# A change to a kernel

A Trainium2 kernel in raw Bass. Each change is traced through the code before it is run; then its result is given, and at the end why.

## The inputs

From the reference program:

~~~python
D_MODEL = 1024
BATCH = 1
SEQ = 256
DEPTH = 2
N_MIXERS = 2
DN_HEADS = 8
DN_HEAD_DIM = 128
DN_DIM = DN_HEADS * DN_HEAD_DIM
DN_CONV = 4
DN_CHUNK = 64
DN_IN = 4 * DN_DIM + 2 * DN_HEADS
MB_HEADS = 8
MB_HEAD_DIM = D_MODEL // MB_HEADS
MB_DIM = MB_HEADS * MB_HEAD_DIM
MB_BLOCK = 256
MB_TOPK = 3
MB_QCHUNK = 16
D_FF = 4 * D_MODEL
RMS_EPS = 1e-6
N_DN_LAYERS = (DEPTH + 1) // 2
N_MB_LAYERS = DEPTH // 2
DEPTH_2 = 1
CHUNK = 64
Q_BLOCK = 128
MEM_LEN = 256
HEAD_DIM = 64
BR_W = 512
N_BRANCH = 4
A_HEADS = BR_W // (2 * HEAD_DIM)
F_HEADS = BR_W // HEAD_DIM
CONV_W = BR_W
CONV_K = 31
SC_W = BR_W
SC_K = 3
IN_COLS = 3 * BR_W + (3 * BR_W + F_HEADS) + 2 * CONV_W + 3 * SC_W
X_HEADS = 4
X_HEAD_DIM = 128
X_W = X_HEADS * X_HEAD_DIM
D_FF_2 = 2816
FFN_K = 3
EPS = 1e-6
_drawn_inputs = setup_inputs
def setup_inputs(seed=0):
    out = dict(first_inputs(seed))
    for name, value in second_inputs(seed + 1).items():
        if name != "x":
            out[name + "_2"] = value
    return out
def setup_inputs(seed=0):
    import zlib
    import numpy as np
    out = dict(_drawn_inputs(seed))
    spreads = {}
    factors = {'dn_out_norm_g': 3.51,
     'b_fgt_2': 33.992,
     'lam_q1_2': 7.963,
     'lam_k1_2': 5.698,
     'lam_k2_2': 5.034,
     'diff_norm_2': 2.888,
     'b_glu_2': 8.0,
     'conv_dw_b_2': 4.078,
     'conv_ln_g_2': 2.929,
     'conv_ln_b_2': 8.0,
     'b_gate_2': 8.0,
     'ffn_dw_b_2': 3.634,
     'mlp_norm_g': 2.805}
    for name, (base, spread) in spreads.items():
        noise = np.random.default_rng([zlib.crc32(name.encode()), seed]).standard_normal(out[name].shape)
        drawn = base * np.exp(spread * noise) if base else spread * noise
        out[name] = __import__('jax').numpy.asarray(drawn.astype(out[name].dtype))
    for name, factor in factors.items():
        out[name] = (out[name] * factor).astype(out[name].dtype)
    return out
~~~

## The kernel

This version passes the check below. Parts that the changes do not touch are left out, as marked.

~~~python
from contextlib import ExitStack
import concourse.bass as bass
from concourse import mybir
F32 = mybir.dt.float32
F32R = mybir.dt.float32r
I32 = mybir.dt.int32
ALU = mybir.AluOpType
ACT = mybir.ActivationFunctionType
AX = mybir.AxisListType.X
P = 128
T = 256
NT = T // P
D = 1024
KT = D // P
RING = 4
RAW = 2
AHEAD = 3
UNIT = 2048
# ... lines 19 to 21 left out
    def __init__(self, sem, value, step=0):
        self.sem, self.value, self.step = sem, value, step
        self.done = (sem, value)
# ... lines 25 to 28 left out
        self.sem, self.count = sem, 0
    def next(self):
        self.count += 1
        return Mark(self.sem, self.count)
# ... lines 33 to 39 left out
    def __init__(self, bank, n, step=0):
        self.bank, self.n, self.step, self.ps = bank, n, step, bank.ps
        self.filled, self.freed = bank.filled, bank.freed
        self.done = (bank.freed, n + 1)
# ... lines 44 to 47 left out
        self.ps, self.filled, self.freed, self.count = ps, filled, freed, 0
    def use(self):
        self.count += 1
        return Use(self, self.count - 1)
# ... lines 52 to 57 left out
        self.sem, self.n = sem, 0
# ... lines 59 to 61 left out
class Part:
    def __init__(self, pe=None, act=None, dve=None, pool=None, acc=None, ready=None, parts=None,
                 uba=None, uss=None, squares=None, on_d=None, y=None, pe_cum=None, dve_cum=None,
                 uc=None, last=None):
        self.pe, self.act, self.dve, self.pool = pe, act, dve, pool
        self.acc, self.ready, self.parts = acc, ready, parts
        self.uba, self.uss, self.squares, self.on_d, self.y = uba, uss, squares, on_d, y
        self.pe_cum, self.dve_cum, self.uc, self.last = pe_cum, dve_cum, uc, last
class Block:
    def __init__(self, U, use=None, dst=None, tokens=False, scale=1.0, uses=None):
        self.U, self.use, self.dst, self.tokens, self.scale, self.uses = U, use, dst, tokens, scale, uses
class Norm:
    def __init__(self, act_tile, dve_before, dve_after, pool_tile, g, pe=None, act_parts=None, dve_parts=None,
                 parts=None, ready=None):
# ... lines 76 to 78 left out
        self.parts, self.ready = parts, ready
# ... lines 80 to 82 left out
        self.e, self.diff, self.ready = e, diff, ready
        self.scores, self.turn, self.values, self.turn_y = scores, turn, values, turn_y
        self.exp, self.turned, self.squares, self.y_hi = exp, turned, squares, y_hi
        self.max, self.normalise, self.scaled, self.y_lo = max, normalise, scaled, y_lo
        self.root = root
def build(nc, A, out):
    ctx = ExitStack()
    with ctx:
# ... lines 91 to 95 left out
        whi = sb("whi", [P, RING, UNIT], F32R)
        wlo = sb("wlo", [P, RING, UNIT], F32R)
        xhi = sb("xhi", [P, KT, T], F32R)
        xlo = sb("xlo", [P, KT, T], F32R)
        hhi = sb("hhi", [P, 2, 2, T], F32R)
        hlo = sb("hlo", [P, 2, 2, T], F32R)
# ... lines 102 to 114 left out
        smo = sb("smo", [P, 64])
# ... lines 116 to 121 left out
        bhi = sb("bhi", [P, 16, T], F32R)
        blo = sb("blo", [P, 16, T], F32R)
# ... lines 124 to 127 left out
        G, O = banks[:4], banks[4:]
        raw_in = [sem(f"raw_in{s}") for s in range(RAW)]
        hi_ready, lo_ready, unit_begun = sem("hi_ready"), sem("lo_ready"), sem("unit_begun")
# ... lines 131 to 147 left out
        a2d = Signal(sem("a2d"))
        d2a = Signal(sem("d2a"))
        d2p = Signal(sem("d2p"))
# ... lines 151 to 157 left out
        def f32(ap):
            return ap.bitcast(F32)
# ... lines 160 to 163 left out
        def features(W, col, row=0):
            if isinstance(col, int):
                return W[row:row + D, col:col + 256].rearrange("(k p) n -> p k n", p=P)
            return W[row:row + D, bass.ds(col, 256)].rearrange("(k p) n -> p k n", p=P)
# ... lines 168 to 171 left out
        def unit(src):
            stream.append(("unit", state["U"], src))
            state["U"] += 1
            return state["U"] - 1
        def unit_loop(iterations, srcs):
            assert len(srcs) % RING == 0
            stream.append(("loop", state["U"], iterations, srcs))
            U = state["U"]
# ... lines 180 to 183 left out
        def load(sp, U, src, n=0, i=0):
            s = U % RAW
            if U >= RAW:
                sp.wait_ge(lo_ready, at_unit(U - RAW + 1, n, i))
# ... lines 188 to 191 left out
        def split_hi(act, U, n=0, i=0):
            V = U + AHEAD
            if not n and V >= total_units:
                return
            s = V % RING
            r = V % RAW
            act.wait_ge(raw_in[r], 16 * (V // RAW + 1) + (16 * (n // RAW) * i if n else 0))
            if V >= RING:
                act.wait_ge(unit_begun, at_unit(V - RING + 2, n, i))
            nc.scalar.activation(whi[:, s, :], raw[:, r, :], ACT.Copy).then_inc(hi_ready, 1)
        def split_lo(dve, U, n=0, i=0):
            V = U + AHEAD
            if not n and V >= total_units:
                return
            s = V % RING
            dve.wait_ge(hi_ready, at_unit(V + 1, n, i))
            nc.vector.tensor_tensor(wlo[:, s, :], raw[:, V % RAW, :], f32(whi[:, s, :]),
                                    ALU.subtract).then_inc(lo_ready, 1)
        def mm3(pe, o, shi, slo, mhi, mlo, first, last, begins_unit=False):
            ins = pe.matmul(o, shi, mhi, start=first, stop=False, skip_group_check=True)
            if begins_unit:
                ins.then_inc(unit_begun, 1)
            pe.matmul(o, shi, mlo, start=False, stop=False, skip_group_check=True)
            return pe.matmul(o, slo, mhi, start=False, stop=last, skip_group_check=True)
        psum_ss = sb("psum_ss", [P, 4])
        sm_hi, sm_lo = Signal(sem("sm_hi")), Signal(sem("sm_lo"))
        def wview(w, s, k):
            return w[:, s, :].rearrange("p (k n) -> p k n", k=k)
        def gemm_features(pe, U, use, ahi, alo, n=0, i=0, kts=KT, wk0=0, begins=True):
            s = U % RING
            pe.wait_ge(lo_ready, at_unit(U + 1, n, i))
            if use.n: pe.wait_ge(use.freed, use.at(i))
            wh, wl = wview(whi, s, KT), wview(wlo, s, KT)
            for f in range(2):
                for k in range(kts):
                    fs = slice(f * P, (f + 1) * P)
                    ins = mm3(pe, use.ps[:, f * T:(f + 1) * T], wh[:, wk0 + k, fs], wl[:, wk0 + k, fs],
# ... lines 229 to 234 stand in the diff
            if use.n: pe.wait_ge(use.freed, use.n)
            wh, wl = wview(whi, s, KT), wview(wlo, s, KT)
            for t in range(NT):
                for k in range(KT):
                    ts = slice(t * P, (t + 1) * P)
                    ins = mm3(pe, use.ps[:, t * T:(t + 1) * T], ahi[:, k, ts], alo[:, k, ts],
                              wh[:, k, :], wl[:, k, :], t == 0 and k == 0, t == 1 and k == KT - 1,
                              t == 0 and k == 0)
            ins.then_inc(use.filled, 1)
        def gemm_rows(pe, U, uses, ahi, alo, first=False, last=False, n=0, i=0):
            s = U % RING
            pe.wait_ge(lo_ready, at_unit(U + 1, n, i))
            wh, wl = wview(whi, s, 2), wview(wlo, s, 2)
            order = [(k, t) for t in range(NT) for k in range(2)] if last else \
                [(k, t) for k in range(2) for t in range(NT)]
            for k, t in order:
                ts = slice(t * P, (t + 1) * P)
                for c in range(2):
                    cs = slice(c * 512, (c + 1) * 512)
                    use = uses[2 * t + c]
                    if first and k == 0 and use.n:
                        pe.wait_ge(use.freed, use.n)
                    ins = mm3(pe, use.ps[:, :], ahi[:, k, ts], alo[:, k, ts], wh[:, k, cs],
                              wl[:, k, cs], first and k == 0, last and k == 1,
                              k == 0 and t == 0 and c == 0)
                    if last and k == 1:
                        ins.then_inc(use.filled, 1)
# ... lines 262 to 277 left out
        convw = fc[:, 0:96].rearrange("p (j k) -> p j k", j=4)
# ... lines 279 to 282 left out
        diff_g, dn_gn = fc[:, 336:337], fc[:, 337:338]
# ... lines 284 to 324 left out
        def load_gain(pool, g):
            if g < len(gains):
                if g >= 2:
                    pool.wait_ge(gain_marks[g - 2].sem, gain_marks[g - 2].value)
                pool.dma_start(gain[:, g % 2, :], gains[g].broadcast_to((P, D))).then_inc(gain_in[g % 2], 16)
# ... lines 330 to 349 left out
        def transposed_norm(src, g_ap, src_ready, dst_hi, dst_lo):
# ... lines 351 to 381 left out
            def act_parts(act):
                for q in range(4):
                    act.wait_ge(uses[q].filled, uses[q].n + 1)
                    nc.scalar.activation(part(dst_hi, q), ps4(q), ACT.Copy).then_inc(hi[q].sem, 1)
# ... lines 386 to 395 left out
        def add_rows(uses):
            def dve_tile(dve, t):
                for c in range(2):
                    use = uses[2 * t + c]
                    dve.wait_ge(use.filled, use.n + 1)
                    hs = h[:, t, c * 512:(c + 1) * 512]
                    nc.vector.tensor_tensor(hs, use.ps[:, :], hs, ALU.add).then_inc(use.freed, 1)
            return Norm(None, dve_tile, None, None, None, ready=lambda t: uses[2 * t + 1].done)
        def add_normed_rows(uses, g_ap):
# ... lines 405 to 436 left out
            return Norm(act_tile, dve_before, dve_after, lambda pool, t: pool_root(pool, r, t), g,
                        ready=lambda t: marks[t].done)
        def norm_in_place(src_ready, g_ap):
# ... lines 440 to 453 left out
            return Norm(act_tile, lambda dve, t: dve_mean_square(dve, r, t), dve_after, lambda pool, t: pool_root(pool, r, t), g,
                        ready=lambda t: marks[t].done)
# ... lines 456 to 480 left out
        def mlp(up, down, norm):
# ... lines 482 to 492 left out
            acc = [b.use() for b in O]
# ... lines 494 to 500 left out
            def dve_a(dve, U, p_, use, hi_, f_, lo_, n=0, i=0):
# ... lines 502 to 506 left out
                nc.vector.tensor_tensor(hlo[:, p_].rearrange("p k n -> p (k n)"), hid_q[:, p_, :],
                                                   f32(hhi[:, p_].rearrange("p k n -> p (k n)")), ALU.subtract).then_inc(lo_.sem, 1)
            def pe_f(pe):
# ... lines 510 to 523 left out
            def act_f(act):
# ... lines 525 to 533 left out
            def dve_f(dve):
# ... lines 535 to 545 left out
        qkv = extra[:, 96:96 + 6144].rearrange("p (f t) -> p f t", f=24)
        zt = common[:, 0:2048].rearrange("p (f t) -> p f t", f=8)
# ... lines 548 to 565 left out
        nbk, nbek, kdec = (sm[:, 208 + 16 * j:224 + 16 * j].rearrange("p (t n) -> p t n", t=2) for j in range(3))
        sso, fo = (smo[:, 16 * j:16 * j + 16].rearrange("p (t n) -> p t n", t=2) for j in range(2))
# ... lines 568 to 575 stand in the diff
            def pe_in(pe):
                wait_parts(pe, norm)
                pe.wait_ge(sm_lo.sem, sm_lo.value)
                for t in range(NT):
                    for k in range(KT):
                        ts = slice(t * P, (t + 1) * P)
# ... lines 582 to 614 stand in the diff
                            ft = 2 * u + f
                            sh = 3 - j
                            if j < 2:
                                dve.wait_ge(dve_self.sem, dve_self.n - 1)
                            ins = nc.vector.scalar_tensor_tensor(
                                qkv[:, ft, sh:T], uses[u].ps[:, f * T:(f + 1) * T - sh],
                                convw[:, j, ft:ft + 1], qkv[:, ft, sh:T], ALU.mult, ALU.add)
# ... lines 622 to 625 left out
            def pool_in(pool):
                for u in range(8):
                    pool.wait_ge(silus[u].sem, silus[u].value)
# ... lines 629 to 635 stand in the diff
            z_d, u_d = d2a.next(), d2a.next()
            g_d = d2t.next()
            ugc, ugl = O[2].use(), O[3].use()
            gc_a, kl_a = a2d.next(), a2d.next()
            def pe_s(pe):
                pe.wait_ge(squares[7].sem, squares[7].value)
                if uss.n: pe.wait_ge(uss.freed, uss.n)
                for x in range(2):
                    for t in range(NT):
                        for hd in range(HN):
                            c = 16 * x + 8 * t + hd
                            ins = pe.matmul(uss.ps[:, c:c + 1], sq[:, 8 * x + hd, t * P:(t + 1) * P],
# ... lines 648 to 653 stand in the diff
                if ugl.n: pe.wait_ge(ugl.freed, ugl.n)
                pe.matmul(ugl.ps[:, 0:8], ones[:, :], sm[:, 48:56], start=True, stop=True).then_inc(ugl.filled, 1)
            def act_s(act):
# ... lines 657 to 659 left out
                nc.scalar.activation(tmp[0], ba[:, :, 0:8], ACT.Exp, scale=-1.0).then_inc(e1.sem, 1)
                act.wait_ge(z_d.sem, z_d.value)
                nc.scalar.activation(tmp[2], tmp[2], ACT.Exp, scale=-1.0).then_inc(e2.sem, 1)
                act.wait_ge(u_d.sem, u_d.value)
                nc.scalar.activation(tmp[4], tmp[3], ACT.Ln).then_inc(l1.sem, 1)
                act.wait_ge(ugc.filled, ugc.n + 1)
# ... lines 666 to 671 stand in the diff
                    ins.then_inc(dc.sem, dc.add(1))
                    dve.wait_ge(dc.sem, dc.n)
# ... lines 674 to 703 left out
                link(nc.vector.tensor_tensor(nbek, nbk, egc, ALU.mult))
                dve.wait_ge(ugl.filled, ugl.n + 1)
# ... lines 706 to 716 stand in the diff
            uD = [bs[t][0].use() for t in range(NT)]
            uG = [bs[t][1].use() for t in range(NT)]
            uKQ = [bs[t][2].use() for t in range(NT)]
            uRB = [bs[t][3].use() for t in range(NT)]
            b_done = [d2t.next() for _ in range(NT)]
            b_free = [p2d.next() for _ in range(NT)]
            uT = [bs[t][2].use() for t in range(NT)]
            lv = []
            for s in range(1, 7):
                lv.append([(bs[t][0].use(), bs[t][1].use(), bs[t][2].use() if s < 6 else None) for t in range(NT)])
            uV = [bs[t][3].use() for t in range(NT)]
# ... lines 728 to 736 stand in the diff
            def flat(ap):
                return ap.rearrange("p h n -> p (h n)")
            def kt_(hd, t):
                return qkv[:, 8 + H0 + hd, t * P:(t + 1) * P]
            def qt_(hd, t):
                return qkv[:, H0 + hd, t * P:(t + 1) * P]
# ... lines 743 to 748 left out
            def pe_f(pe):
# ... lines 750 to 763 left out
                for s in range(6):
# ... lines 765 to 779 left out
                    if s == 0:
                        for t in range(NT):
                            if uV[t].n: pe.wait_ge(uV[t].freed, uV[t].n)
                            for hd in range(4):
                                ins = pe.transpose(blk(uV[t], hd), qkv[:, 16 + H0 + hd, t * P:(t + 1) * P],
# ... lines 785 to 791 left out
                four(pe, uU0, lambda hd: xt[:, 0, hd, :], lambda hd: vb[0][:, hd, :])
                pe.wait_ge(uU0.freed, uU0.n + 1)
# ... lines 794 to 806 stand in the diff
                    for e in range(2):
                        for t in range(NT):
# ... lines 809 to 814 stand in the diff
                    nc.scalar.activation(flat(dk[:, t]), uD[t].ps[:, :], ACT.Exp).then_inc(uD[t].freed, 1)
                for t in range(NT):
                    act.wait_ge(uT[t].filled, uT[t].n + 1)
                    nc.scalar.activation(flat(xi[:, t]), uT[t].ps[:, :], ACT.Copy).then_inc(uT[t].freed, 1)
                for s in range(6):
                    for t in range(NT):
                        use = lv[s][t][0]
                        act.wait_ge(use.filled, use.n + 1)
                        nc.scalar.activation(flat(yb[:, t]), use.ps[:, :], ACT.Copy).then_inc(use.freed, 1)
                    if s < 5:
                        for t in range(NT):
                            use = lv[s][t][2]
                            act.wait_ge(use.filled, use.n + 1)
                            nc.scalar.activation(flat(xi[:, t]), use.ps[:, :], ACT.Copy).then_inc(use.freed, 1)
                    if s == 0:
                        for t in range(NT):
                            act.wait_ge(uV[t].filled, uV[t].n + 1)
                            for hd in range(4):
# ... lines 833 to 838 stand in the diff
                                               scale=kdec[:, 0, H0 + hd:H0 + hd + 1])
                ins.then_inc(uK.freed, 1)
                act.wait_ge(uU0.filled, uU0.n + 1)
                nc.scalar.activation(flat(dgu[:, 0]), uU0.ps[:, :], ACT.Copy).then_inc(uU0.freed, 1)
                act.wait_ge(uS.filled, uS.n + 1)
# ... lines 844 to 849 stand in the diff
                                               scale=egc[:, 1, H0 + hd:H0 + hd + 1])
                ins.then_inc(uQS.freed, 1)
                act.wait_ge(uU1.filled, uU1.n + 1)
                nc.scalar.activation(flat(dgu[:, 1]), uU1.ps[:, :], ACT.Copy).then_inc(uU1.freed, 1)
                act.wait_ge(uO0.freed, uO0.n + 1)
                for t in range(NT):
                    if t == 1:
                        act.wait_ge(uO1.freed, uO1.n + 1)
                    for hd in range(4):
                        ins = nc.scalar.activation(dk[:, t, hd, :], dgb[:, t, hd, :], ACT.Square,
# ... lines 860 to 869 stand in the diff
                for t in range(NT):
                    for hd in range(4):
                        nc.vector.tensor_scalar(dgu[:, t, hd, :], upper[:, :],
                                                gg[:, t, H0 + hd:H0 + hd + 1], None, ALU.mult)
# ... lines 874 to 879 stand in the diff
                        nc.vector.scalar_tensor_tensor(
                            dk[:, t, hd, :], dk[:, t, hd, :], rk[:, t, H0 + hd:H0 + hd + 1], upper[:, :],
# ... lines 882 to 903 left out
                for hd in range(4):
                    ins = nc.vector.scalar_tensor_tensor(vb[1][:, hd, :], blk(uKS, hd),
# ... lines 906 to 911 stand in the diff
                dve.wait_ge(o_ss.sem, o_ss.value)
                nc.vector.tensor_scalar(fo[:, :, H0:H0 + 4], sso[:, :, H0:H0 + 4], 1.0 / 128, EPS,
                                                    ALU.mult, ALU.add).then_inc(o_ms.sem, 1)
                dve.wait_ge(o_rt.sem, o_rt.value)
                nc.vector.tensor_tensor(fo[:, :, H0:H0 + 4], fo[:, :, H0:H0 + 4],
                                                      rq[:, :, H0:H0 + 4], ALU.mult).then_inc(dve_self.sem, dve_self.add(1))
                dve.wait_ge(dve_self.sem, dve_self.n)
                for pr in range(2):
                    for e in range(2):
                        for t in range(NT):
                            hd = 2 * pr + e
# ... lines 923 to 937 stand in the diff
                        pool.wait_ge(before.on_d[1].sem, before.on_d[1].value)
                    nc.gpsimd.tensor_copy(xt[:, t], bc3(ident[:, :], 4)).then_inc(b_free[t].sem, 1)
# ... lines 940 to 947 stand in the diff
                for k in range(n_units):
                    if inner and k == 2:
# ... lines 950 to 956 stand in the diff
                    split_hi(act, u)
                    if inner and k == 0:
                        act_tiles(act, inner)
                    elif inner and k == 1:
                        inner.act_parts(act)
            def dve_f(dve):
                for k, u in enumerate(us):
                    split_lo(dve, u)
                    if inner and k == 0:
                        dve_tiles(dve, inner)
                    elif inner and k == 1:
                        inner.dve_parts(dve)
            return Part(pe=pe_f, act=act_f, dve=dve_f, acc=acc)
        def two(ap):
            return ap.rearrange("p (f t) -> p f t", f=2)
        def block_of(W, c0, bank, dst=None, tokens=False, scale=1.0, row=0):
            return Block(U=unit(features(W, c0, row)), use=bank.use(), dst=dst, tokens=tokens, scale=scale)
        def block_product(pe, b, ahi=xhi, alo=xlo):
            (gemm_tokens if b.tokens else gemm_features)(pe, b.U, b.use, ahi, alo)
        def block_copy(act, b):
            act.wait_ge(b.use.filled, b.use.n + 1)
            nc.scalar.activation(b.dst, b.use.ps[:, :], ACT.Copy, scale=b.scale).then_inc(b.use.freed, 1)
# ... lines 979 to 988 left out
        def attend(e, q_use, k_use, v_use, q, k, v, n_lane, kind, slopes=None, ydst=None,
# ... lines 990 to 994 left out
            us = [O[x].use() for x in range(n_lane)]
# ... lines 996 to 999 left out
            y_hi = att_y.many(len(uv))
            buf = [lbuf[x] for x in range(n_lane)]
            mcol, scol = mx[:, 0:8], mx[:, 8:16]
            def pe_scores(pe):
                pe.wait_ge(q_use.freed, q_use.n + 1)
                pe.wait_ge(k_use.freed, k_use.n + 1)
                for x in range(n_lane):
                    if us[x].n: pe.wait_ge(us[x].freed, us[x].n)
                    for t, (a_, b_) in enumerate(segs):
                        last = extra_scores is None
# ... lines 1010 to 1013 left out
                    ins.then_inc(us[x].filled, 1)
            def dve_max(dve):
                for x in range(n_lane):
                    dve.wait_ge(us[x].filled, us[x].n + 1)
# ... lines 1018 to 1024 left out
                    nc.vector.scalar_tensor_tensor(buf[x], mask, slope, us[x].ps[:, 0:W_],
                                                              ALU.mult, ALU.add).then_inc(us[x].freed, 1)
                for x in range(n_lane):
                    if full:
                        continue
                    dve.wait_ge(us[x].freed, us[x].n + 1)
# ... lines 1031 to 1036 left out
            def act_exp(act):
                act.wait_ge(m_neg.sem, m_neg.value)
                for x in range(n_lane):
                    for t, (a_, b_) in enumerate(segs):
                        src = us[x].ps[:, a_:b_] if full else buf[x][:, a_:b_]
                        c = 2 * x + t
                        ins = nc.scalar.activation(buf[x][:, a_:b_], src, ACT.Exp, bias=mcol[:, c:c + 1],
                                                   scale=scale, accum_out=scol[:, c:c + 1])
                        if full and t == 1:
                            ins.then_inc(us[x].freed, 1)
                if not full:
                    ins.then_inc(e_done.sem, 1)
            def dve_scale(dve):
                if full:
                    dve.wait_ge(us[n_lane - 1].freed, us[n_lane - 1].n + 1)
# ... lines 1052 to 1088 left out
            def act_turn(act):
                for x in t_lanes:
                    act.wait_ge(ut[x].filled, ut[x].n + 1)
                    nc.scalar.activation(buf[x], ut[x].ps[:, 0:W_], ACT.Copy).then_inc(ut[x].freed, 1)
            def pe_values(pe):
                if v_use:
                    pe.wait_ge(v_use.freed, v_use.n + 1)
                for n, x in enumerate(t_lanes):
# ... lines 1097 to 1107 left out
                    if kind == "half":
                        u, pr = uv[x // 2], slice(64 * (x % 2), 64 * (x % 2) + 64)
# ... lines 1110 to 1132 left out
            if kind != "diff":
                def act_y(act):
                    for n, u in enumerate(uv):
                        act.wait_ge(u.filled, u.n + 1)
                        nc.scalar.activation(ydst(0, n), u.ps[:, 0:w], ACT.Copy).then_inc(y_hi[n].sem, 1)
                def dve_y(dve):
                    for n, u in enumerate(uv):
                        dve.wait_ge(y_hi[n].sem, y_hi[n].value)
# ... lines 1141 to 1330 left out
        def block2(norm, gates0):
# ... lines 1332 to 1339 left out
            SHORT, CONV, TRIO, MIX = 0, 6, 10, 22
            S = []
# ... lines 1342 to 1415 left out
            DVE_TILES = 3
# ... lines 1417 to 1769 left out
        def conv_mlp(norm):
            W, WD = A["w_up_2"][0], A["w_down_2"][0]
            FF = WD.shape[0]
# ... lines 1773 to 1804 left out
            def act_block(act, b, i):
                act.wait_ge(b.uses[0].freed, b.uses[0].at(i) + 1)
                nc.scalar.activation(cg[b.p], cg[b.p], ACT.Silu).then_inc(b.sl.sem, 1)
            def act_hi(act, b, i):
                act.wait_ge(b.pr.sem, b.pr.at(i))
                nc.scalar.activation(hhi[:, b.p].rearrange("p k n -> p (k n)"), prod[b.p], ACT.Copy).then_inc(b.hi.sem, 1)
            def dve_half(dve, b, half, i):
# ... lines 1812 to 1815 left out
                for tap, sh in ((1, 1), (0, 2)):
                    if tap == 0:
                        dve.wait_ge(b.mid[half].sem, b.mid[half].at(i))
                    for f in range(2):
                        ft = b.ft + f + half * (FF // P)
# ... lines 1821 to 1826 left out
            def dve_block(dve, b, i):
                dve.wait_ge(b.sl.sem, b.sl.at(i))
                dve.wait_ge(b.uses[1].freed, b.uses[1].at(i) + 1)
                nc.vector.tensor_tensor(prod[b.p], cg[b.p], cg[2 + b.p], ALU.mult).then_inc(b.pr.sem, 1)
                dve.wait_ge(b.hi.sem, b.hi.at(i))
                nc.vector.tensor_tensor(hlo[:, b.p].rearrange("p k n -> p (k n)"), prod[b.p],
                                                    f32(hhi[:, b.p].rearrange("p k n -> p (k n)")),
                                                    ALU.subtract).then_inc(b.lo.sem, 1)
            def static_block(j):
                us = [unit(features(W, 256 * j)), unit(features(W, FF + 256 * j))]
# ... lines 1837 to 1862 left out
            acc = [b.use() for b in O]
# ... lines 1864 to 1866 left out
            def pe_f(pe):
# ... lines 1868 to 1900 left out
            def act_f(act):
# ... lines 1902 to 1909 left out
            def dve_f(dve):
# ... lines 1911 to 1919 left out
        def narrow(n, loaded, hi_m, lo_m):
            def act_f(act):
                act.wait_ge(loaded, 16)
                nc.scalar.activation(smh[:, :, 0:n], smr[:, :, 0:n], ACT.Copy).then_inc(hi_m.sem, 1)
            def dve_f(dve):
                dve.wait_ge(hi_m.sem, hi_m.value)
                nc.vector.tensor_tensor(sml[:, :, 0:n], smr[:, :, 0:n], f32(smh[:, :, 0:n]),
                                        ALU.subtract).then_inc(lo_m.sem, 1)
            return Part(act=act_f, dve=dve_f)
        def turned_constants():
            use = O[0].use()
            def pe_f(pe):
# ... lines 1932 to 1937 left out
            def act_f(act):
# ... lines 1939 to 1941 left out
                nc.scalar.activation(fc[:, 3 * P:3 * P + g_rows[3]], use.ps[:, 3 * P:3 * P + g_rows[3]],
                                     ACT.Copy).then_inc(use.freed, 1)
                act.wait_ge(use.freed, use.n + 1)
            def dve_f(dve):
# ... lines 1946 to 1959 left out
        def pool_load_memory(pool):
            done = groups_dn[0].on_d[1]
            pool.wait_ge(done.sem, done.value)
            for t in range(NT):
                pool.dma_start(mem_tiles[t], A["mem_2"][0][t * P:(t + 1) * P, :]).then_inc(mem_in, 16)
        def pool_masks_block1(pool):
            last = groups_dn[1].y[1]
            pool.wait_ge(last.sem, last.value)
# ... lines 1968 to 1977 left out
        def pool_between_blocks(pool):
            for sem_, value in block1.ready[-1]:
# ... lines 1980 to 1985 left out
            pool_causal(pool, causal_mask)
# ... lines 1987 to 2003 stand in the diff
        mlp0 = mlp(A["mlp_w_up"][0], A["mlp_w_down"][0], norm_mlp0)
        add_mlp0 = add_rows(mlp0.acc)
# ... lines 2006 to 2012 stand in the diff
        add_mlp1 = add_rows(mlp1.acc)
        kv2, kv3 = memory_block(2, norm_mem), memory_block(3, norm_mem)
        norm_final = norm_in_place(add_mlp1.ready, A["final_norm_g"].rearrange("(a n) -> a n", a=1))
        norm_mix = transposed_norm([h[:, t, :] for t in range(NT)], A["norm_mix_pre_2"], norm_final.ready, xhi, xlo)
        fg_weights = narrow(8, fg_in, sm2, sm_lo2)
        gates = forget_gates(norm_mix)
        mix = block2(norm_mix, gates)
# ... lines 2020 to 2026 stand in the diff
        out_rows = add_normed_rows(ffn.acc, A["norm_ffn_post_2"])
# ... lines 2028 to 2030 left out
        def _(sp):
            for item in stream:
                if item[0] == "unit":
# ... lines 2034 to 2040 left out
            for t in range(NT):
                sp.wait_ge(*out_rows.ready(t))
# ... lines 2043 to 2230 left out
~~~

## The check

Each version is built for the chip and then run in the instruction-level simulator with its race detector on. The run must end, and the outputs must be finite and agree with the reference within bounds. A version can fail by a data race, a semaphore race, a deadlock, NaN or inf, wrong values, a read of memory that it has not written, or a refusal by the build. The simulator fills memory that was never written with NaN and refuses most reads of bytes that still belong to an earlier tile. The race detector takes semaphore waits and drains, with what follows from them, as order. Queue order serves between TensorE's matmuls and transposes, except in the row-tile case below; on another engine it does not order a compute instruction's write after an earlier compute instruction's read, whatever the distance. It also counts as data races, when nothing orders them, two engines on one PSUM bank and 32-partition quadrant, reads included; two matmuls from different row tiles of one tiling mode into one bank and quadrant; and two Pool instructions in which different Q7 cores both read or both write the same 16 partitions, the cores being counted from each operand's start partition. A wait on an engine's compute instruction covers its earlier compute instructions. Most reads of SBUF or PSUM bytes last written under another tensor's name are refused, padding included.

## Change 1, to the kernel above

~~~diff
--- before.py
+++ after.py
@@ -229,6 +229,20 @@
                               ahi[:, k, :], alo[:, k, :], f == 0 and k == 0,
                               f == 1 and k == kts - 1, begins and f == 0 and k == 0)
             ins.then_inc(use.filled, 1)
+        def features_part(pe, U, use, ahi, alo, first, last):
+            s = U % RING
+            if first == 0:
+                pe.wait_ge(lo_ready, U + 1)
+                if use.n:
+                    pe.wait_ge(use.freed, use.n)
+            wh, wl = wview(whi, s, KT), wview(wlo, s, KT)
+            for n in range(first, last):
+                f, k = n // KT, n % KT
+                fs = slice(f * P, (f + 1) * P)
+                ins = mm3(pe, use.ps[:, f * T:(f + 1) * T], wh[:, k, fs], wl[:, k, fs], ahi[:, k, :], alo[:, k, :],
+                          n == 0, n == 2 * KT - 1, n == 0)
+            if last == 2 * KT:
+                ins.then_inc(use.filled, 1)
         def gemm_tokens(pe, U, use, ahi, alo):
             s = U % RING
             pe.wait_ge(lo_ready, U + 1)
@@ -568,8 +582,8 @@
         msn = smo[:, 32:64]
         def deltanet_in(norm):
             W = A["dn_w_in"][0]
-            units = [unit(features(W, 256 * u)) for u in range(16)]
-            uses = [G[u % 4].use() for u in range(16)]
+            units = [unit(features(W, 256 * u)) for u in range(12)]
+            uses = [G[u % 4].use() for u in range(12)]
             uba = O[0].use()
             first_tap, silus, squares = a2d.many(12), a2p.many(12), p2t.many(8)
             uss = O[1].use()
@@ -582,33 +596,27 @@
                         ins = mm3(pe, uba.ps[:, 16 * t:16 * t + 16], xhi[:, k, ts], xlo[:, k, ts],
                                   smh[:, k, :], sml[:, k, :], t == 0 and k == 0, t == 1 and k == KT - 1)
                 ins.then_inc(uba.filled, 1)
-                for u in range(16):
+                for u in range(12):
                     gemm_features(pe, units[u], uses[u], xhi, xlo)
             def finish_unit(act, u):
                 act.wait_ge(uses[u].freed, uses[u].n + 1)
                 nc.scalar.activation(qkv[:, 2 * u:2 * u + 2, :], qkv[:, 2 * u:2 * u + 2, :],
                                                      ACT.Silu).then_inc(silus[u].sem, 1)
             def act_in(act):
-                for u in range(16):
+                for u in range(12):
                     split_hi(act, units[u])
-                    if 1 <= u <= 12:
+                    if u:
                         finish_unit(act, u - 1)
                     act.wait_ge(uses[u].filled, uses[u].n + 1)
-                    if u < 12:
-                        for f in range(2):
-                            ft = 2 * u + f
-                            ins = nc.scalar.activation(qkv[:, ft, :], uses[u].ps[:, f * T:(f + 1) * T], ACT.Copy,
-                                                       scale=convw[:, 3, ft:ft + 1])
-                        ins.then_inc(first_tap[u].sem, 1)
-                    else:
-                        nc.scalar.activation(
-                            zt[:, 2 * (u - 12):2 * (u - 12) + 2, :],
-                            uses[u].ps[:, :].rearrange("p (f t) -> p f t", f=2), ACT.Silu).then_inc(uses[u].freed, 1)
+                    for f in range(2):
+                        ft = 2 * u + f
+                        ins = nc.scalar.activation(qkv[:, ft, :], uses[u].ps[:, f * T:(f + 1) * T], ACT.Copy,
+                                                   scale=convw[:, 3, ft:ft + 1])
+                    ins.then_inc(first_tap[u].sem, 1)
+                finish_unit(act, 11)
             def dve_in(dve):
-                for u in range(16):
+                for u in range(12):
                     split_lo(dve, units[u])
-                    if u >= 12:
-                        continue
                     dve.wait_ge(first_tap[u].sem, first_tap[u].value)
                     for j in (2, 1, 0):
                         for f in range(2):
@@ -629,7 +637,13 @@
                     s2 = slice(2 * u, 2 * u + 2)
                     nc.gpsimd.tensor_tensor(sq[:, s2, :], qkv[:, s2, :], qkv[:, s2, :], ALU.mult).then_inc(squares[u].sem, 1)
             return Part(pe=pe_in, act=act_in, dve=dve_in, pool=pool_in, uba=uba, uss=uss, squares=squares)
+        def z_block(j, bank):
+            return block_of(A["dn_w_in"][0], 3 * D + 256 * j, bank)
+        def act_z(act, b, j, func):
+            act.wait_ge(b.use.filled, b.use.n + 1)
+            nc.scalar.activation(zt[:, 2 * j:2 * j + 2, :], two(b.use.ps[:, :]), func).then_inc(b.use.freed, 1)
         def deltanet_scalars(proj):
+            z = z_block(0, G[0])
             uba, uss, squares = proj.uba, proj.uss, proj.squares
             roots = p2d.next()
             al, e1, e2, l1 = a2d.many(4)
@@ -648,6 +662,7 @@
                                             ones[:, 0:1], start=(c == 0), stop=(c == 31),
                                             skip_group_check=True)
                 ins.then_inc(uss.filled, 1)
+                block_product(pe, z)
                 pe.wait_ge(g_d.sem, g_d.value)
                 if ugc.n: pe.wait_ge(ugc.freed, ugc.n)
                 pe.matmul(ugc.ps[:, 0:16], upper[:, :], sm[:, 48:64], start=True, stop=True).then_inc(ugc.filled, 1)
@@ -666,6 +681,8 @@
                 nc.scalar.activation(egc, ugc.ps[:, 0:16].rearrange("p (t n) -> p t n", t=2), ACT.Exp).then_inc(gc_a.sem, 1)
                 act.wait_ge(ugl.freed, ugl.n + 1)
                 nc.scalar.activation(kdec[:, 0, :], kdec[:, 0, :], ACT.Exp).then_inc(kl_a.sem, 1)
+                split_hi(act, z.U)
+                act_z(act, z, 0, ACT.Copy)
             def dve_s(dve):
                 dc = dve_self
                 def link(ins):
@@ -706,11 +723,12 @@
                 nc.vector.tensor_tensor(kdec[:, 0, :], ugl.ps[:, 0:8], gcum[:, 0, :], ALU.subtract).then_inc(ugl.freed, 1)
                 dve.wait_ge(kl_a.sem, kl_a.value)
                 link(nc.vector.tensor_tensor(kdec[:, 0, :], kdec[:, 0, :], rk[:, 0, :], ALU.mult))
+                split_lo(dve, z.U)
             def pool_s(pool):
                 pool.wait_ge(uss.freed, uss.n + 1)
                 nc.gpsimd.tensor_tensor(rsq, msn, mhalf[:, :], ALU.pow).then_inc(roots.sem, 1)
-            return Part(pe=pe_s, act=act_s, dve=dve_s, pool=pool_s)
-        def deltanet_group(grp, before=None):
+            return Part(pe=pe_s, act=act_s, dve=dve_s, pool=pool_s, last=z)
+        def deltanet_group(grp, z0, before=None):
             H0 = 4 * grp
             bs = [[G[2 * t], G[2 * t + 1], O[2 * t], O[2 * t + 1]] for t in range(NT)]
             diags = d2t.many(NT)
@@ -728,9 +746,12 @@
             uK = bs[0][2].use()
             uU0, uO0, uS = bs[0][0].use(), bs[0][1].use(), bs[0][3].use()
             uKS, uQS, uU1, uO1 = bs[1][0].use(), bs[1][1].use(), bs[1][2].use(), bs[1][3].use()
+            z1 = z_block(2 * grp + 1, bs[0][2])
+            z_silu = a2d.next()
             o_ss, o_ms, o_rt = a2d.next(), d2p.next(), p2d.next()
             on_d = d2t.many(2)
-            uY = [bs[0][0].use(), bs[0][2].use()]
+            uY = [bs[0][0].use(), bs[0][1].use()]
+            z2 = None if grp else z_block(2, bs[0][2])
             y_hi, y_lo = a2d.many(2), d2t.many(2)
             def blk(use, hd):
                 return use.ps[:, hd * P:(hd + 1) * P]
@@ -794,13 +815,17 @@
                 pe.wait_ge(uK.freed, uK.n + 1)
                 four(pe, uS, lambda hd: kd[:, hd, :], lambda hd: dgu[:, 0, hd, :])
                 four(pe, uO0, lambda hd: at[:, 0, hd, :], lambda hd: dgu[:, 0, hd, :])
+                features_part(pe, z1.U, z1.use, xhi, xlo, 0, 2)
                 pe.wait_ge(uS.freed, uS.n + 1)
                 four(pe, uKS, lambda hd: kt_(hd, 1), lambda hd: st[:, hd, :])
                 four(pe, uQS, lambda hd: qt_(hd, 1), lambda hd: st[:, hd, :])
+                features_part(pe, z1.U, z1.use, xhi, xlo, 2, 4)
                 pe.wait_ge(uKS.freed, uKS.n + 1)
                 four(pe, uU1, lambda hd: xt[:, 1, hd, :], lambda hd: vb[1][:, hd, :])
+                features_part(pe, z1.U, z1.use, xhi, xlo, 4, 7)
                 pe.wait_ge(uU1.freed, uU1.n + 1)
                 four(pe, uO1, lambda hd: at[:, 1, hd, :], lambda hd: dgu[:, 1, hd, :])
+                features_part(pe, z1.U, z1.use, xhi, xlo, 7, 2 * KT)
                 for pr in range(2):
                     pe.wait_ge(on_d[pr].sem, on_d[pr].value)
                     if uY[pr].n: pe.wait_ge(uY[pr].freed, uY[pr].n)
@@ -809,6 +834,8 @@
                             ins = pe.transpose(uY[pr].ps[:, e * T + t * P:e * T + (t + 1) * P],
                                                dgb[:, t, 2 * pr + e, :], ident[:, :])
                     ins.then_inc(uY[pr].filled, 1)
+                if z2:
+                    block_product(pe, z2)
             def act_f(act):
                 for t in range(NT):
                     act.wait_ge(uD[t].filled, uD[t].n + 1)
@@ -833,6 +860,10 @@
                                 ins = nc.scalar.activation(vb[t][:, hd, :], blk(uV[t], hd), ACT.Copy,
                                                            scale=beta[:, t, H0 + hd:H0 + hd + 1])
                             ins.then_inc(uV[t].freed, 1)
+                    if s == 1:
+                        act.wait_ge(z0.use.freed, z0.use.n + 1)
+                        nc.scalar.activation(zt[:, H0:H0 + 2, :], zt[:, H0:H0 + 2, :], ACT.Silu)\
+                            .then_inc(z_silu.sem, 1)
                 act.wait_ge(uK.filled, uK.n + 1)
                 for hd in range(4):
                     ins = nc.scalar.activation(kd[:, hd, :], blk(uK, hd), ACT.Copy,
@@ -844,6 +875,7 @@
                 nc.scalar.activation(flat(st), uS.ps[:, :], ACT.Copy).then_inc(uS.freed, 1)
                 act.wait_ge(uO0.filled, uO0.n + 1)
                 nc.scalar.activation(flat(dgb[:, 0]), uO0.ps[:, :], ACT.Copy).then_inc(uO0.freed, 1)
+                split_hi(act, z1.U)
                 act.wait_ge(uQS.filled, uQS.n + 1)
                 for hd in range(4):
                     ins = nc.scalar.activation(yb[:, 0, hd, :], blk(uQS, hd), ACT.Copy,
@@ -860,10 +892,15 @@
                                                    scale=rq[:, t, H0 + hd:H0 + hd + 1],
                                                    accum_out=sso[:, t, H0 + hd:H0 + hd + 1])
                 ins.then_inc(o_ss.sem, 1)
+                act_z(act, z1, 2 * grp + 1, ACT.Silu)
                 for pr in range(2):
                     act.wait_ge(uY[pr].freed, uY[pr].n + 1)
-                    nc.scalar.activation(xhi[:, H0 + 2 * pr:H0 + 2 * pr + 2, :],
-                                                         ytmp(pr), ACT.Copy).then_inc(y_hi[pr].sem, 1)
+                    nc.scalar.activation(y_parts[pr][0], ytmp(pr), ACT.Copy).then_inc(y_hi[pr].sem, 1)
+                if z2:
+                    split_hi(act, z2.U)
+                    act_z(act, z2, 2, ACT.Copy)
+            y_parts = [(xhi[:, 2 * pr:2 * pr + 2, :], xlo[:, 2 * pr:2 * pr + 2, :]) if grp else
+                       (hhi[:, pr], hlo[:, pr]) for pr in range(2)]
             def ytmp(pr):
                 return flat(xi[:, pr]).rearrange("p (f t) -> p f t", f=2)
             def dve_f(dve):
@@ -874,6 +911,8 @@
                         ins = nc.vector.tensor_scalar(dgb[:, t, hd, :], ident[:, :],
                                                       nbk[:, t, H0 + hd:H0 + hd + 1], None, ALU.mult)
                     ins.then_inc(diags[t].sem, 1)
+                if grp:
+                    split_lo(dve, z0.U)
                 for t in range(NT):
                     dve.wait_ge(uD[t].freed, uD[t].n + 1)
                     for hd in range(4):
@@ -906,6 +945,7 @@
                                                          nbek[:, 1, H0 + hd:H0 + hd + 1], vb[1][:, hd, :],
                                                          ALU.mult, ALU.add)
                 ins.then_inc(uKS.freed, 1)
+                split_lo(dve, z1.U)
                 dve.wait_ge(uQS.freed, uQS.n + 1)
                 dve.wait_ge(uO1.filled, uO1.n + 1)
                 nc.vector.tensor_tensor(flat(dgb[:, 1]), uO1.ps[:, :], flat(yb[:, 0]), ALU.add).then_inc(uO1.freed, 1)
@@ -923,15 +963,16 @@
                             ins = nc.vector.tensor_scalar(dgb[:, t, hd, :], dgb[:, t, hd, :],
                                                           fo[:, t, H0 + hd:H0 + hd + 1], None, ALU.mult)
                     ins.then_inc(on_d[pr].sem, 1)
+                dve.wait_ge(z_silu.sem, z_silu.value)
+                dve.wait_ge(z1.use.freed, z1.use.n + 1)
                 for pr in range(2):
                     dve.wait_ge(uY[pr].filled, uY[pr].n + 1)
                     hs = slice(H0 + 2 * pr, H0 + 2 * pr + 2)
-                    nc.vector.scalar_tensor_tensor(
-                        ytmp(pr), uY[pr].ps[:, :].rearrange("p (f t) -> p f t", f=2), dn_gn, zt[:, hs, :],
-                        ALU.mult, ALU.mult).then_inc(uY[pr].freed, 1)
+                    nc.vector.scalar_tensor_tensor(ytmp(pr), two(uY[pr].ps[:, :]), dn_gn, zt[:, hs, :],
+                                                   ALU.mult, ALU.mult).then_inc(uY[pr].freed, 1)
                     dve.wait_ge(y_hi[pr].sem, y_hi[pr].value)
-                    nc.vector.tensor_tensor(xlo[:, hs, :], ytmp(pr), f32(xhi[:, hs, :]),
-                                                            ALU.subtract).then_inc(y_lo[pr].sem, 1)
+                    nc.vector.tensor_tensor(y_parts[pr][1], ytmp(pr), f32(y_parts[pr][0]), ALU.subtract)\
+                        .then_inc(y_lo[pr].sem, 1)
             def pool_f(pool):
                 for t in range(NT):
                     if before:
@@ -940,8 +981,9 @@
                 pool.wait_ge(o_ms.sem, o_ms.value)
                 nc.gpsimd.tensor_tensor(fo[:, :, H0:H0 + 4], fo[:, :, H0:H0 + 4],
                                                     mhalf[:, 0:8].rearrange("p (t n) -> p t n", t=2), ALU.pow).then_inc(o_rt.sem, 1)
-            return Part(pe=pe_f, act=act_f, dve=dve_f, pool=pool_f, on_d=on_d, y=y_lo)
-        def rows_gemm(W, ahi, alo, ready, n_units, inner=None):
+            return Part(pe=pe_f, act=act_f, dve=dve_f, pool=pool_f, on_d=on_d, y=y_lo, last=z2, parts=y_parts)
+        def rows_gemm(W, operands, ready, inner=None):
+            n_units = len(operands)
             us = [unit(rows(W, 256 * k)) for k in range(n_units)]
             acc = [b.use() for b in O]
             def pe_f(pe):
@@ -950,7 +992,7 @@
                         inner.pe(pe)
                     for sem_, value in ready[k]:
                         pe.wait_ge(sem_, value)
-                    gemm_rows(pe, us[k], acc, ahi[:, 2 * k:2 * k + 2, :], alo[:, 2 * k:2 * k + 2, :],
+                    gemm_rows(pe, us[k], acc, *operands[k],
                               first=(k == 0), last=(k == n_units - 1))
             def act_f(act):
                 for k, u in enumerate(us):
@@ -1987,17 +2029,19 @@
         mem_tiles = [qkv[:, f:f + 4, :].rearrange("p f t -> p (f t)") for f in (0, 16)]
         sm1, sm_lo = sm_hi.next(), Signal(sem("narrow_lo_1")).next()
         sm2, sm_lo2 = sm_hi.next(), Signal(sem("narrow_lo_2")).next()
+        def pairs(n):
+            return [(bhi[:, 2 * k:2 * k + 2, :], blo[:, 2 * k:2 * k + 2, :]) for k in range(n)]
         constants = turned_constants()
         ba_weights = narrow(16, ba_in, sm1, sm_lo)
         norm_dn = transposed_norm([h[:, t, :] for t in range(NT)], A["mix_norm_g"][0:1], lambda t: (x_in, 16), xhi, xlo)
         proj_dn = deltanet_in(norm_dn)
         scalars_dn = deltanet_scalars(proj_dn)
-        group0 = deltanet_group(0)
-        groups_dn = [group0, deltanet_group(1, group0)]
+        group0 = deltanet_group(0, scalars_dn.last)
+        groups_dn = [group0, deltanet_group(1, group0.last, group0)]
         norm_mem = transposed_norm(mem_tiles, A["norm_mem_2"], lambda t: (mem_in, 16 * NT), bhi[:, 8:16, :],
                                    blo[:, 8:16, :])
-        out_dn = rows_gemm(A["dn_w_out"][0], xhi, xlo, [[groups_dn[k // 2].y[1].done] for k in range(4)], 4,
-                           norm_mem)
+        out_dn = rows_gemm(A["dn_w_out"][0], groups_dn[0].parts + groups_dn[1].parts,
+                           [[groups_dn[k // 2].y[1].done] for k in range(4)], norm_mem)
         kv0 = memory_block(0, norm_mem)
         add_dn = add_rows(out_dn.acc)
         norm_mlp0 = transposed_norm([h[:, t, :] for t in range(NT)], A["mlp_norm_g"][0:1], add_dn.ready, xhi, xlo)
@@ -2006,7 +2050,7 @@
         kv1 = memory_block(1, norm_mem)
         norm_mb = transposed_norm([h[:, t, :] for t in range(NT)], A["mix_norm_g"][1:2], add_mlp0.ready, xhi, xlo)
         block1 = moba(norm_mb)
-        out_mb = rows_gemm(A["mb_w_out"][0], bhi, blo, block1.ready, 4)
+        out_mb = rows_gemm(A["mb_w_out"][0], pairs(4), block1.ready)
         add_mb = add_rows(out_mb.acc)
         norm_mlp1 = transposed_norm([h[:, t, :] for t in range(NT)], A["mlp_norm_g"][1:2], add_mb.ready, xhi, xlo)
         mlp1 = mlp(A["mlp_w_up"][1], A["mlp_w_down"][1], norm_mlp1)
@@ -2020,7 +2064,7 @@
         add_mix = add_normed_rows(mix.acc, A["norm_mix_post_2"])
         norm_cross = transposed_norm([h[:, t, :] for t in range(NT)], A["norm_x_pre_2"], add_mix.ready, xhi, xlo)
         cross = cross_attention(norm_cross, kv3)
-        out_cross = rows_gemm(A["w_xo_2"][0], bhi, blo, cross.ready, 2)
+        out_cross = rows_gemm(A["w_xo_2"][0], pairs(2), cross.ready)
         add_cross = add_normed_rows(out_cross.acc, A["norm_x_post_2"])
         norm_ffn = transposed_norm([h[:, t, :] for t in range(NT)], A["norm_ffn_pre_2"], add_cross.ready, xhi, xlo)
         ffn = conv_mlp(norm_ffn)
~~~

### Trace

1. Hunks in order.
- `features_part`: a feature product in pieces, on `lo_ready`, `unit_begun`, `use.freed`, `use.filled`.
- `deltanet_in`: 16 units become 12 and the Silu-to-`zt` branch goes; `finish_unit(act, 11)` follows the loop.
- `z_block`, `act_z`: columns `3 * D + 256 * j`, copied to `zt[:, 2j:2j+2]`.
- `deltanet_scalars`: z block 0 on G[0], with its product, splits and copy.
- `deltanet_group`: `z1` on O[0] in four pieces, mark `z_silu`, `uY[1]` moved from O[0] to G[1], `z2` on O[0] in group 0 only, y parts in `hhi`/`hlo` (group 0) or `xhi`/`xlo[:, 0:4]` (group 1).
- `rows_gemm`: a list of operand pairs; three calls changed.

2. Unit numbers. Units 0..11 belong to `deltanet_in`, z0 is 12, group 0 makes `z1` = 13 then `z2` = 14, group 1 makes `z1` = 15, and `out_dn` begins at 16. Before, 16 units preceded `out_dn` too, so later numbers stand. Columns: 256·(12+j) = 3072 + 256j, equal to `3 * D + 256 * j`. PE runs 12, 13, 14, 15. ACT splits at 12, 13, 14 (end of group 0), 15. DVE splits at 12, 13, 14 (`if grp: split_lo(dve, z0.U)`), 15. All three agree.

3. Can a split overwrite a slot in use? `split_hi(13)` makes V=16, slot 0, which held unit 12, and waits for `unit_begun` 14. That comes from the n=0 matmul of `z1`, after all of z0. `split_hi(14)` makes V=17, slot 1, where `z1` was read; it waits for 15, the first matmul of `z2`, behind the last piece of `z1`. MATMULs start and complete in program order, as the Trainium skill states for TensorE. V=18 waits for 16 likewise. `wlo` follows `hi_ready` V+1.

4. Does the unit chain deadlock?
- z0 on PE needs `lo_ready` 13, which `split_lo(9)` gives, and G[0] freed 3 (u = 0, 4, 8). It stands before the wait on `g_d` and needs nothing from the scalar chain after `squares[7]`.
- `split_hi(12)` on ACT needs `unit_begun` 13 and raw unit 15, whose load needs `lo_ready` 14 from `split_lo(10)`.
- `split_hi(13)` follows the `uO0` copy. PE issues piece 0..2 right after `uO0`, before `pe.wait_ge(uS.freed, ...)`. Raw unit 16 needs `lo_ready` 15, from `split_lo(11)`.
- `split_hi(14)` needs `z2` begun; PE needs `lo_ready` 15 and `z1` freed, and ACT ran `act_z(act, z1, ...)` earlier. Raw 17 needs `lo_ready` 16, from `split_lo(12)`.
- Group 1's DVE waits for `hi_ready` 18, which ACT gives at the end of group 0 with nothing needed from group 1. `split_hi(15)` needs raw 18, hence `lo_ready` 17 from `split_lo(13)`. No cycle appears.

5. Pieces of `z1`: n = 0,1; 2,3; 4..6; 7..15, sixteen in all, f = n // 8, k = n % 8. Only n=0 has start, and only n=15 increments `filled`. Does any product between them touch O[0]? `uS` is O[1], `uKS` G[2], `uQS` G[3], `uU1` O[2], `uO1` O[3]. A start clears only its own bank's bits, so the open group in O[0] survives. Its f=1 columns find clear bits and overwrite, as `gemm_features` does.

6. Bank uses. O[0] is taken in the order `uK`, `z1`, `z2`; `z1` waits on the ACT read of `uK`, and `z2` on `act_z` of `z1`. G[1] is taken by `uO0`, then `uY[1]`; ACT's copy into `dgb[:, 0]` frees `uO0`, and `if uY[pr].n` waits for it. G[0] passes `uses[8]`, z0, `uD[0]`. The wait before `uD` is among left-out lines and was already needed for the earlier owner. `rows_gemm` waits on `use.freed` before its first write to O[0].

7. Signal values must be met in creation order. In the group the a2d marks are created as `z_silu`, `o_ss`, `y_hi`; ACT increments at s == 1, then the squares, then the y copies. The d2t order `diags`, `b_done`, `on_d`, `y_lo` is unchanged. In `deltanet_in`, `silus[11]` now comes after the loop, behind `first_tap[11]`, on another signal and still after `silus[10]`. DVE frees `uses[11]` without ACT's further help: `split_lo(11)` needs `hi_ready` 15, already given by `split_hi(11)`.

8. `zt` contents. z0 is copied raw to 0:2, Silu'd in place at s == 1 of group 0; the line `act.wait_ge(z0.use.freed, z0.use.n + 1)` orders the read after the write on ACT. `z1` writes 2:4 with Silu. `z2` writes 4:6 raw, and group 1's Silu covers `H0:H0 + 2` = 4:6; its `z1` has j = 3, 6:8. DVE waits for `z_silu` and for `z1.use.freed` before reading all four. Every column gets Silu exactly once.

9. The xhi hazard. Group 0 would have overwritten `xhi` while `z2` and group 1's `z1` still read it; that would be a race. It is closed by `(hhi[:, pr], hlo[:, pr])` for group 0. In group 1, ACT writes `xhi[:, 0:4]` after `act_z` waited for `z1.use.filled`, which follows PE's last `xhi`/`xlo` read of that projection. DVE writes `xlo` after `z1.use.freed`, which carries the same order.

10. The borrowed `hhi`/`hlo`. Their shape is [P, 2, 2, T], so `hhi[:, pr]` is [P, 2, 256], matching `ytmp(pr)` and `ahi[:, k, ts]`. Writes precede PE reads, for `ready[k]` is `y[1].done` of the right group, and `y_lo[1]` follows both `y_hi` waits and `y_lo[0]`. Operand k holds heads 2k, 2k+1: hhi 0, hhi 1, xhi 0:2, xhi 2:4, against rows 256k. The first MLP writes `hhi` only after up products over a norm of rows that `out_dn` filled, so PE's reads come first. Earlier users of `hhi`, if any, are not in printed lines.

11. Scratch and engine rules. `ytmp` still lives in `xi`; DVE's y subtraction precedes group 1's `diags`, as before. PSUM copies are on ACT with fp32 or F32R SBUF outputs; no Pool or DMA operand in PSUM is added. `y_parts`, `two` and `block_of` are defined before the part functions or constructors call them. `pairs(4)` and `pairs(2)` reproduce the former `bhi`/`blo` slices.

12. Memory loads into `qkv` 0:4 and 16:20 after group 0's `on_d[1]` touch neither `xhi` nor `zt`. The Pool write to `xt` keeps its wait on `before.on_d[1]`.

13. Weighing: no fault was reached. The riskiest new access is group 1's y write into `xhi`/`xlo`, still operands of the last projection; ACT's wait on `z1.use.filled` inside `act_z` and DVE's wait on `z1.use.freed` close it. Left-out bank waits and other users of `hhi` leave a small doubt. The forecast is a pass.

Verdict before the run: it passes the check (chance of passing: 88 in 100).

### Result

The version passed the check.

## Why change 1 passed

A near version failed with a data race:

~~~text
RaceCondition: Single-core race (core 0)
READ(smo) without proper synchronization with prior op WRITE(smo) which is Activation instruction #139, but this READ is only synchronized with Activation instructions through #138.
Prior Instruction I-729 : ACT Activation wait:S[freed1]>=12 out=[dt.float32@common_set+2048:[[9848, 128], [1, 128]], dt.float32@smo_set:[[64, 128], [1, 1]]] in=[dt.float32@common_set+4096:[[9848, 128], [1, 128]], 0, dt.float32@sm_set+96:[[256, 128], [1, 1]], 0] func=ActivationFunctionType.Square 
[cut]
~~~

From that version to this one:

~~~diff
--- before.py
+++ after.py
@@ -748,9 +748,9 @@
             uKS, uQS, uU1, uO1 = bs[1][0].use(), bs[1][1].use(), bs[1][2].use(), bs[1][3].use()
             z1 = z_block(2 * grp + 1, bs[0][2])
+            z_silu = a2d.next()
             o_ss, o_ms, o_rt = a2d.next(), d2p.next(), p2d.next()
             on_d = d2t.many(2)
             uY = [bs[0][0].use(), bs[0][1].use()]
             z2 = None if grp else z_block(2, bs[0][2])
-            z_silu = a2d.next()
             y_hi, y_lo = a2d.many(2), d2t.many(2)
             def blk(use, hd):
~~~

The place most easily broken is the order of marks on the shared signal `a2d`. `next()` gives each mark the next count, and a waiter tests only `wait_ge(sem, value)`, so marks must be incremented in the order of their creation. That rule comes from the code.

In `deltanet_group`, ACT increments `z_silu` at `if s == 1:`, long before the squares increment `o_ss`. The version that passes writes `z_silu = a2d.next()` before `o_ss, o_ms, o_rt = a2d.next(), d2p.next(), p2d.next()`, so the lower value belongs to the earlier increment.

The near version creates `z_silu` after `o_ss`. With N the count before both, `o_ss` is N+1, and the early Silu already brings the semaphore there. `dve.wait_ge(o_ss.sem, o_ss.value)` then no longer covers the squares.

The message agrees. Its prior write is an ACT `Square` writing one column of `smo`, which matches `accum_out=sso[...]`. The reader is cut off; it is likely the DVE `tensor_scalar` on `sso`. Coverage "through #138" is likely the `uU1` copy, which DVE learns of through `uO1.filled`.

On a chip (not run) DVE could read `sso` before the sums are written.

The trace in hindsight. The forecast was right. Step 7 decided it: it lists the creation order `z_silu`, `o_ss`, `y_hi` and matches it with ACT's increments. Step 13 ranked the `xhi`/`xlo` write as riskiest instead; the near run shows the mark order was at least as delicate.



Step 4's "G[0] freed 3" counts only the printed uses and rests on left-out lines. For G[1] the printed uses before `uO0` are 3 + 1 + 6 = 10, giving a wait for 11, while the message prints `freed1` >= 12. If that is G[1], one earlier use is unprinted, so G[0] may have one as well.

The pass settles, for the simulator, the doubts over left-out bank waits and other users of `hhi`.

To carry over. When a change adds a mark to a counting semaphore shared by one engine's instructions, compare the order of the `next()` calls with the order in which that engine increments them; a mark created late but incremented early lets an older wait pass too soon.
